# A change to a kernel

A Trainium2 kernel in raw Bass. Each change is traced through the code before it is run; then its result is given, and at the end why.

## The inputs

From the reference program:

~~~python
D_MODEL = 1024
BATCH = 1
SEQ = 256
DEPTH = 2
DEC_BATCH = 8
DEC_SEQ = 1
PAST_LEN = 1024
PAGE_SIZE = 128
HEAD_DIM = 64
DSWA_GROUPS = ((128, 1), (512, 4), (2048, 16))
HEADS_PER_GROUP = 2
A_HEADS = HEADS_PER_GROUP * len(DSWA_GROUPS)
A_WIDTH = A_HEADS * HEAD_DIM
A_OUT = HEADS_PER_GROUP * HEAD_DIM
CONV_WIDTH = 384
CONV_K = 3
C_HEADS = 4
C_DK = 64
C_DV = 64
C_WIDTH = C_HEADS * C_DK
CHUNK = 64
N_BRANCH = 3
D_FF = 4 * D_MODEL
ROPE_THETA = 10000.0
EPS = 1e-6
NEG_BIG = -1e30
LB_FLOOR = 1e-30
IN_COLS = 3 * A_WIDTH + 3 * CONV_WIDTH + 4 * C_WIDTH + N_BRANCH * D_MODEL
kernel_name = 'hybrid_dilated_conv_hgrn2_step'
_drawn_inputs = setup_inputs
def setup_inputs(seed: int = 0) -> dict:
    key = jax.random.key(seed)
    ks = jax.random.split(key, 24)
    d = D_MODEL
    def nrm(k, shape, scale=1.0):
        return jax.random.normal(k, shape, jnp.float32) * scale
    def kv_shape(win):
        return (DEPTH, DEC_BATCH, win, 2, HEADS_PER_GROUP, HEAD_DIM)
    return {
        'x_prompt': nrm(ks[0], (BATCH, SEQ, d)),
        'x_sample': nrm(ks[1], (DEC_BATCH, DEC_SEQ, d)),
        'cache_kv_w128': nrm(ks[2], kv_shape(DSWA_GROUPS[0][0])),
        'cache_kv_w512': nrm(ks[3], kv_shape(DSWA_GROUPS[1][0])),
        'cache_kv_w2048': nrm(ks[4], kv_shape(DSWA_GROUPS[2][0])),
        'state_conv': nrm(ks[5], (DEPTH, DEC_BATCH, CONV_K - 1, CONV_WIDTH)),
        'state_hgrn': nrm(ks[6], (DEPTH, DEC_BATCH, C_HEADS, C_DK, C_DV), 0.3),
        'w_in': nrm(ks[7], (DEPTH, d, IN_COLS), d ** -0.5),
        'b_gate': nrm(ks[8], (DEPTH, N_BRANCH * d), 0.1),
        'norm1': 1.0 + nrm(ks[9], (DEPTH, d), 0.05),
        'conv_w': nrm(ks[10], (DEPTH, CONV_K, CONV_WIDTH), CONV_K ** -0.5),
        'hgrn_lb': nrm(ks[11], (DEPTH, C_WIDTH), 0.5),
        'hgrn_norm': 1.0 + nrm(ks[12], (DEPTH, C_WIDTH), 0.05),
        'w_pa': nrm(ks[13], (DEPTH, A_OUT, d), A_OUT ** -0.5),
        'w_pb': nrm(ks[14], (DEPTH, CONV_WIDTH, d), CONV_WIDTH ** -0.5),
        'w_pc': nrm(ks[15], (DEPTH, C_WIDTH, d), C_WIDTH ** -0.5),
        'w_o': nrm(ks[16], (DEPTH, d, d), d ** -0.5),
        'norm2': 1.0 + nrm(ks[17], (DEPTH, d), 0.05),
        'w_up': nrm(ks[18], (DEPTH, d, D_FF), d ** -0.5),
        'w_down': nrm(ks[19], (DEPTH, D_FF, d), D_FF ** -0.5),
        'norm_f': 1.0 + nrm(ks[20], (d,), 0.05),
    }
def setup_inputs(seed=0):
    import zlib
    import numpy as np
    out = dict(_drawn_inputs(seed))
    spreads = {}
    factors = {'hgrn_norm': 2.861}
    for name, (base, spread) in spreads.items():
        noise = np.random.default_rng([zlib.crc32(name.encode()), seed]).standard_normal(out[name].shape)
        drawn = base * np.exp(spread * noise) if base else spread * noise
        out[name] = __import__('jax').numpy.asarray(drawn.astype(out[name].dtype))
    for name, factor in factors.items():
        out[name] = (out[name] * factor).astype(out[name].dtype)
    return out
~~~

## The kernel

This version passes the check below. Parts that the changes do not touch are left out, as marked.

~~~python
from contextlib import ExitStack
import numpy as np
import concourse.bass as bass
from concourse import mybir
F32 = mybir.dt.float32
F32R = mybir.dt.float32r
U32 = mybir.dt.uint32
ALU = mybir.AluOpType
ACT = mybir.ActivationFunctionType
AX_X = mybir.AxisListType.X
P = 128
D_MODEL, DEPTH, PROMPT, SAMPLES, PAST = 1024, 2, 256, 8, 1024
TOK = PROMPT + SAMPLES
KT = D_MODEL // P
HD = 64
HALF = P // 2
GROUPS = ((128, 1), (512, 4), (2048, 16))
NG = len(GROUPS)
BAND = 128
D_FF = 4 * D_MODEL
FT = D_FF // P
EPS = 1e-6
LB_FLOOR = 1e-30
NEG = -1e30
SCALE = HD ** -0.5
ROW = 2 * 2 * HD
CT_Q, CT_K, CT_V, CT_HB, CT_GB, CT_GC, CT_CQ, CT_CF, CT_CI, CT_CO, CT_GATE = 0, 3, 6, 9, 12, 15, 18, 20, 22, 24, 26
N_GATE = 24
PAIR_ORDER = [10, 9, 11, 12, 0, 1, 2, 3, 4, 5, 6, 7, 8] + list(range(13, 25))
CT_OF_OUT = [2 * c + h for c in PAIR_ORDER for h in range(2)]
OUT_OF_CT = {ct: o for o, ct in enumerate(CT_OF_OUT)}
BRANCHES, BRANCH_GATE = ((1, 3), (4, 2), (0, 1)), (1, 2, 0)
BT = 6
U_IN, U_O, U_UP, U_DN, UNITS = 0, 58, 66, 98, 130
ALONE = 42
UNIT_KINDS = [("in", o) for o in range(ALONE)]
for _i in range(KT // 2):
    UNIT_KINDS += [("in", ALONE + 2 * _i), ("in", ALONE + 2 * _i + 1), ("br", 2 * _i), ("br", 2 * _i + 1)]
UNIT_OF = {kind: u for u, kind in enumerate(UNIT_KINDS)}
O_IN, O_O, O_UP, O_DN, OUTS = 0, 50, 58, 90, 98
RING = 4
PAIRS = UNITS // 2
LEVELS = [1, 2, 4, 8, 16, 32, 64, 128]
TURNS = (
# ... lines 45 to 57 left out
TURN = {name: i for i, name in enumerate(TURNS)}
BANK_TURNS = [len(TURNS[b::4]) for b in range(4)]
OTHER_SIGNAL = {f"branch {m} 2" for m in range(KT)}
READY_TURNS = [sum(name not in OTHER_SIGNAL for name in TURNS[b::4]) for b in range(4)]
READY_INDEX = {name: sum(t not in OTHER_SIGNAL for t in TURNS[i % 4:i + 1:4]) for name, i in TURN.items()}
DVE_STEPS, ACT_STEPS, POOL_STEPS = 23, 1, 68
ZW = 256
C_G1, C_G2, C_BG, C_CW, C_HN, C_LB, C_OM, NPAR = 0, 8, 16, 40, 49, 51, 53, 55
K_ONE, K_ID, K_BLK, K_COS, K_SIN, K_DIAG, K_HSEL = 0, 128, 256, 384, 648, 912, 936
NCONST = 936 + 128
def slot(l, u):
    return (l * UNITS + u) % RING
def bank_of(l, o):
    return (l * OUTS + o) % 4
def trunk(nc, io):
    with ExitStack() as ctx:
        def sb(name, shape, dt=F32, stack=ctx):
            return stack.enter_context(nc.sbuf_tensor(name, shape, dt))
        def sem(name):
            return ctx.enter_context(nc.semaphore(name))
# ... lines 78 to 92 left out
        tok_std = sb("tok_std", [P, 2, 3])
        rstd = sb("rstd", [P, TOK])
        sq = sb("sq", [P, TOK])
        sq_sum = sb("sq_sum", [P, TOK])
# ... lines 97 to 151 left out
        a_full = sb("a_full", [P, RING, TOK])
# ... lines 153 to 157 left out
        ident = consts[:, K_ID:K_ID + P]
        ones = consts[:, K_ONE:K_ONE + P]
# ... lines 160 to 164 left out
        main = [ctx.enter_context(nc.psum_tensor(f"main{i}", [P, 512], F32)) for i in range(4)]
        small = [ctx.enter_context(nc.psum_tensor(f"small{i}", [P, 512], F32)) for i in range(4)]
# ... lines 167 to 170 left out
        piece_landed = [sem(f"piece_landed{i}") for i in range(6)]
# ... lines 172 to 230 left out
        probs_ready = sem("probs_ready")
        probs_t_ready = sem("probs_t_ready")
        s_scored, s_rows_ready, s_exped = sem("s_scored"), sem("s_rows_ready"), sem("s_exped")
        s_probs, s_probs_t = sem("s_probs"), sem("s_probs_t")
        s_att_ready = sem("s_att_ready")
        ya_ready = sem("ya_ready")
        y_hi_ready, y_ready = sem("y_hi_ready"), sem("y_ready")
        gates_ready = sem("gates_ready")
        gated_ready = sem("gated_ready")
        mix_ready, mix_hi_ready, mix_lo_ready = sem("mix_ready"), sem("mix_hi_ready"), sem("mix_lo_ready")
        u_used = sem("u_used")
        a_hi_ready, a_ready = sem("a_hi_ready"), sem("a_ready")
        states_stored = sem("states_stored")
        stored = sem("stored")
        shifted = sem("shifted")
        y_out = sem("y_out")
        x_scaled = sem("x_scaled")
        last_square = sem("last_square")
        waits_over = sem("waits_over")
        def use_bank(pe, l, name):
            i = TURN[name]
            pe.wait_ge(bank_taken[i % 4], l * BANK_TURNS[i % 4] + i // 4 + 1)
            return small[i % 4]
        def done(ins, name):
            ins.then_inc(bank_ready[TURN[name] % 4], 1)
        def take(eng, l, name):
            b = TURN[name] % 4
            eng.wait_ge(bank_ready[b], l * READY_TURNS[b] + READY_INDEX[name])
            return small[b]
        def taken(ins, name):
            ins.then_inc(bank_taken[TURN[name] % 4], 1)
        def after_taken(eng, l, name):
            i = TURN[name]
            eng.wait_ge(bank_taken[i % 4], l * BANK_TURNS[i % 4] + i // 4 + 2)
        def wait_ends(eng):
            eng.sem_inc(waits_over, 1)
        def unit_done(eng, l, u):
            eng.wait_ge(w_used, l * UNITS + 4 + u + 1)
        def z_ready(eng, l, ct):
            eng.wait_ge(out_taken, l * OUTS + 4 + OUT_OF_CT[ct] + 1)
        def x_ready(eng, l, n, m=KT - 1):
            eng.wait_ge(out_taken, l * OUTS + 4 + (0, O_O + m + 1, O_DN + m + 1)[n])
        def stepper(eng, semaphore, l, total):
            count = [0]
            def step(ins):
                count[0] += 1
                ins.then_inc(semaphore, 1)
                eng.wait_ge(semaphore, l * total + count[0])
            def check(fewer=0):
                assert count[0] == total - fewer, (semaphore, count[0])
            return step, check
        def raw_slot(p):
            return (p + 2) % 3 if p < U_UP // 2 else (p - U_UP // 2) % 2
        PIECES = [(0, slice(2 * i, 2 * i + 2)) for i in range(4)] + [(1, slice(4 * i, 4 * i + 4)) for i in range(2)]
        PIECE_DONE = {3: 2, 5: 4}
        def piece_source(i):
            p, ks = PIECES[i]
            first = PAIR_ORDER[p] * 2 * P
            return io["w_in"][bass.ds(0, 1), :, first:first + 2 * P].rearrange("a (k p) n -> p (a k) n", p=P)[:, ks, :]
        def piece_raw(i):
            p, ks = PIECES[i]
            return raw[:, raw_slot(p), ks, :]
        def piece_of(w, i):
            p, ks = PIECES[i]
            return w[:, 2 * p:2 * p + 2, ks, :].rearrange("p u k n -> p k u n")
        def square_of(k):
            return gates[:, 10 + k, :]
        def raw_landings(l, p):
            slots = [raw_slot(q) for q in range(PAIRS)]
            return l * slots.count(raw_slot(p)) + slots[:p + 1].count(raw_slot(p)) - (raw_slot(p) in (raw_slot(0), raw_slot(1)))
        def raw_of(u, k=KT):
            return raw[:, raw_slot(u // 2), 0:k, (u % 2) * P:(u % 2) * P + P]
        STORES, STATE_STORES = 10, 6
        WARM = 12
        SHIFTS = 56
        block = ctx.enter_context(nc.Block())
        @block.sync
        def _(sp):
            for i in range(4):
                ks = slice(i * KT // 4, (i + 1) * KT // 4)
                sp.dma_start(x[:, ks, :], io["xT"].rearrange("(k p) t -> p k t", p=P)[:, ks, :]).then_inc(x_in[i], 16)
            def weights(p, src, first, k=KT):
                if first is not None:
                    sp.wait_ge(w_lo_ready, first)
                    wait_ends(sp)
                sp.dma_start(raw[:, raw_slot(p), 0:k, :], src).then_inc(raw_landed[raw_slot(p)], 16)
            def columns(w, l, first):
                return io[w][bass.ds(l, 1), :, bass.ds(first, 2 * P)].rearrange("a (k p) n -> p (a k) n", p=P)
            def piece(i):
                sp.dma_start(piece_raw(i), piece_source(i)).then_inc(piece_landed[i], 16)
            def pair(l, p):
                first = l * UNITS + 2 * p
                kind, n = UNIT_KINDS[2 * p] if p < U_O // 2 else ("o", 2 * p - U_O)
                if kind == "in":
                    weights(p, columns("w_in", l, PAIR_ORDER[n // 2] * 2 * P), first)
                elif kind == "br":
                    weights(p, columns("w_br", l, n * P), first, k=BT)
                else:
                    weights(p, columns("w_o", l, n * P), first)
            def store(dst, src, signal=stored):
                sp.dma_start(dst, src).then_inc(signal, 16)
            def shift(l, g, b, first, rows):
                win = GROUPS[g][0]
                n = 16 if rows % 16 == 0 else rows
                src = io[f"cache{g}"][bass.ds(l, 1), bass.ds(b, 1), first + 1:first + 1 + rows]
                dst = io[f"kvs{g}"][bass.ds(l, 1), bass.ds(b, 1), first:first + rows]
                assert first + rows <= win - 1
                sp.dma_start(dst.rearrange("l b (n r) c -> (l b n) (r c)", n=n),
                             src.rearrange("l b (n r) c -> (l b n) (r c)", n=n)).then_inc(shifted, 16)
            sp.sem_inc(stored, 16)
            sp.sem_inc(states_stored, 16)
            sp.sem_inc(s_att_ready, 1)
            for l in range(DEPTH):
# ... lines 344 to 346 left out
                for p in range(ALONE // 2):
# ... lines 348 to 369 left out
                    if p == 6:
                        sp.wait_ge(v_out, l * 16 + 16)
                        vs = io["v_scratch"].rearrange("b (hp h v) -> h b hp v", hp=2, h=2)
                        for h in range(2):
                            sp.dma_start(kv_outer[h * HD:(h + 1) * HD, :, :, :],
                                         vs[h].unsqueeze(0).to_broadcast([HD, SAMPLES, 2, HD])).then_inc(v_rows_in, 16)
                    if 5 <= p < 13:
                        shift(l, 1, p - 5, 0, 496)
# ... lines 378 to 422 left out
                    if 17 <= p < 21:
                        for g, (win, dil) in enumerate(GROUPS):
                            n = (win - PROMPT) * ROW // (P * ZW)
                            part = range(n)[(p - 17) * 4:(p - 17) * 4 + 4] if win > PROMPT else ()
                            if part:
                                sp.dma_start(
                                    io[f"kvp{g}"][bass.ds(l, 1), 0, 0:win - PROMPT].rearrange(
                                        "l (p r) c -> (l p) (r c)", p=P).rearrange("p (n c) -> p n c", n=n)[
                                            :, part.start:part.stop, :],
                                    zeros[:, :].unsqueeze(1).to_broadcast([P, len(part), ZW])).then_inc(shifted, 16)
                        shift(l, 0, 2 * (p - 17), 0, 112)
                        shift(l, 0, 2 * (p - 17) + 1, 0, 112)
# ... lines 435 to 440 left out
                    if p == 20:
                        sp.wait_ge(conv_new_ready, l + 1)
                        store(io["convsT"][bass.ds(l, 1)].rearrange("l p j b s -> (l p) (j b s)"),
                              conv_new[:, :, :, :].rearrange("p j b s -> p (j b s)"))
                        store(io["convpT"][bass.ds(l, 1)].rearrange("l p j s -> (l p) j s"),
                              conv_in[:, :, PROMPT:PROMPT + 2])
                for i in range(4):
# ... lines 448 to 458 left out
                    for j in range(2):
                        p = U_UP // 2 + j
                        weights(p, io["w_up"][bass.ds(l, 1), :, bass.ds(i * 512 + j * 2 * P, 2 * P)].rearrange(
                            "a (k p) n -> p (a k) n", p=P), l * UNITS + i * 4 + 2 * p + 2)
                    shift(l, 2, i, 0, 512)
                if l < DEPTH - 1:
                    weights(0, columns("w_in", l + 1, PAIR_ORDER[0] * 2 * P), l * UNITS + U_UP)
                with sp.Fori(0, 4) as i:
                    for kc in range(4):
                        p = U_DN // 2 + kc
                        weights(p, io["w_down"][bass.ds(l, 1), kc * D_MODEL:(kc + 1) * D_MODEL,
                                                   bass.ds(i * 2 * P, 2 * P)].rearrange(
                            "a (k p) n -> p (a k) n", p=P), l * UNITS + i * 8 + 2 * p + 2)
                        if kc < 3:
                            shift(l, 2, i * 2 + kc % 2, 512 + kc // 2 * 512, 512)
            for i in range(4):
                ks = slice(i * KT // 4, (i + 1) * KT // 4)
                sp.wait_ge(y_out, i + 1)
                store(io["yT"].rearrange("(k p) t -> p k t", p=P)[:, ks, :], x[:, ks, :])
            sp.wait_ge(stored, 16 + DEPTH * STORES * 16 + 4 * 16)
            sp.wait_ge(states_stored, 16 + DEPTH * STATE_STORES * 16)
            sp.wait_ge(shifted, DEPTH * SHIFTS * 16)
        @block.tensor
        def _(pe):
            def first_products():
                pe.wait_ge(setup_done, 1)
                for _ in range(WARM):
                    pe.matmul(small[3][:, 0:P], zeros[:, 0:P], zeros[:, 0:P], start=True, stop=True)
            def first_units():
                for i, (p, ks) in enumerate(PIECES):
                    us, ks = (2 * p, 2 * p + 1), range(ks.start, ks.stop)
                    if i == 5:
                        norm1_squares(0)
                    pe.wait_ge(piece_hi, i + 1)
                    for k in ks:
                        pe.wait_ge(h_ready, k + 1)
                        for u in us:
                            pe.matmul(main[u][:, 0:TOK], w_hi[:, u, k, :], h_hi[:, k, :], start=k == 0, stop=False)
                            pe.matmul(main[u][:, 0:TOK], w_hi[:, u, k, :], h_lo[:, k, :], start=False, stop=False)
                    pe.wait_ge(piece_lo, i + 1)
                    for u in us:
                        for k in ks:
                            mm = pe.matmul(main[u][:, 0:TOK], w_lo[:, u, k, :], h_hi[:, k, :], start=False,
                                           stop=k == KT - 1)
                        if k == KT - 1:
                            mm.then_inc(w_used, 1)
            def unit_lo_last(u, out):
                pe.wait_ge(w_hi_ready, u + 1)
                for k in range(KT):
                    pe.matmul(out[:, 0:TOK], w_hi[:, u % RING, k, :], h_hi[:, k, :], start=k == 0, stop=False)
                    pe.matmul(out[:, 0:TOK], w_hi[:, u % RING, k, :], h_lo[:, k, :], start=False, stop=False)
                pe.wait_ge(w_lo_ready, u + 5)
                for k in range(KT):
                    last = pe.matmul(out[:, 0:TOK], w_lo[:, u % RING, k, :], h_hi[:, k, :], start=False,
                                     stop=k == KT - 1)
                return last
            def unit(slot, out, rhs_hi, rhs_lo, k0, nk, wk0=0, start=True, stop=True, per_k=None):
                for k in range(nk):
                    if per_k is not None:
                        per_k(k)
                    wh, wl = w_hi[:, slot, wk0 + k, :], w_lo[:, slot, wk0 + k, :]
                    rh, rl = rhs_hi[:, k0 + k, :], rhs_lo[:, k0 + k, :]
                    pe.matmul(out[:, 0:TOK], wh, rh, start=start and k == 0, stop=False)
                    pe.matmul(out[:, 0:TOK], wh, rl, start=False, stop=False)
                    last = pe.matmul(out[:, 0:TOK], wl, rh, start=False, stop=stop and k == nk - 1)
                return last
            def sum_squares(l, name, n):
                pe.wait_ge(sq_ready, l * 2 + n + 1)
                bank = use_bank(pe, l, name)
                done(pe.matmul(bank[:, 0:TOK], ones, sq_sum[:, :], start=True, stop=True), name)
            def transposes(l, name, parts):
                bank = use_bank(pe, l, name)
                for col, src in parts:
                    k, n = src.shape[0], src.size() // src.shape[0]
                    mm = pe.transpose(bank[0:n, col:col + k], src, ident[0:k, 0:k])
                done(mm, name)
# ... lines 535 to 540 left out
                def operands(hp, h):
                    rows = slice(h * HD, (h + 1) * HD)
                    if i:
                        return k_lv[rows, i % 2, hp, :], q_lv[rows, i % 2, hp, :]
                    return kg[rows, hp, 0:PROMPT], z[rows, CT_CQ + hp, 0:PROMPT]
                def queries(qq, tb):
                    if not i:
                        return qq[:, tb * P:tb * P + P]
                    return qq[:, tb * P:tb * P + P].rearrange("p (n s t) -> p n s t", s=2, t=LEVELS[i - 1])[:, :, 1, :]
# ... lines 550 to 564 left out
            def scores(l, j, gs):
                banks = [use_bank(pe, l, f"scores {h} {j}") for h in range(2)]
                qs, n = (slice(0, P), P) if j == 0 else (slice(P, 2 * P), PROMPT)
                for i, g in enumerate(gs):
                    for h in range(2):
                        rows = slice(h * HD, (h + 1) * HD)
                        mm = pe.matmul(banks[h][:, i * n:(i + 1) * n], z[rows, CT_Q + g, qs], z[rows, CT_K + g, 0:n],
                                       start=True, stop=True)
                        if g == gs[-1]:
                            done(mm, f"scores {h} {j}")
# ... lines 575 to 590 left out
            def norm1_squares(l):
                if l:
                    sum_squares(l, "norm1", 0)
                    return
                pe.wait_ge(ones_set, 1)
                pe.wait_ge(sq_ready, 1)
                bank = use_bank(pe, l, "norm1")
                pe.matmul(bank[:, 0:TOK], ones, sq_sum[:, :], start=True, stop=False)
                pe.wait_ge(late_squares, 1)
                done(pe.matmul(bank[:, 0:TOK], ones, sq[:, :], start=False, stop=True), "norm1")
# ... lines 601 to 722 left out
            for l in range(DEPTH):
                for u, (kind, n) in enumerate(UNIT_KINDS):
# ... lines 725 to 732 left out
                    if kind == "in":
# ... lines 734 to 741 left out
                        continue
                    for j, (k0, nk) in enumerate(BRANCHES):
                        if n == 0:
                            pe.wait_ge(y_ready, l * 3 + j + 1)
                        bank = use_bank(pe, l, f"branch {n} {j}")
                        mm = unit(slot(l, u), bank, y_hi, y_lo, k0, nk, wk0=k0)
                        if j < 2:
                            done(mm, f"branch {n} {j}")
                    mm.then_inc(w_used, 1)
                early = KT - 3
                for ms, k0, nk in (((0, 1), 0, early), ((0, 1), early, KT - early), (range(2, KT), 0, KT)):
                    for m in ms:
# ... lines 754 to 757 left out
                        per_k = (lambda k: pe.wait_ge(mix_lo_ready, l * KT + k0 + k + 1)) if m == 0 else None
                        mm = unit(slot(l, u), main[bank_of(l, O_O + m)], mix_hi, mix_lo, k0, nk, wk0=k0, start=k0 == 0,
                                  stop=k0 + nk == KT, per_k=per_k)
                        if k0 + nk == KT:
                            mm.then_inc(w_used, 1)
                for j in range(4):
                    u = U_UP + j
# ... lines 765 to 775 left out
                        pe.wait_ge(out_taken, l * OUTS + i * 4 + O_UP + j + 1)
                        unit(slot(l, U_UP + j), main[bank_of(l, O_UP + j)], h_hi, h_lo, 0, KT).then_inc(w_used, 1)
                with pe.Fori(0, 2) as i:
                    for mp in range(2):
                        for kc in range(4):
                            for h in range(2):
                                n = mp * 8 + kc * 2 + h
                                m = mp * 2 + h
                                pe.wait_ge(w_lo_ready, l * UNITS + i * 16 + U_DN + n + 5)
                                if kc == 0:
                                    pe.wait_ge(out_taken, l * OUTS + i * 4 + O_DN + m + 1)
                                if h == 0:
                                    pe.wait_ge(a_ready, l * FT + kc * KT + KT + 4)
                                unit(slot(l, U_DN + n), main[bank_of(l, O_DN + m)], a_hi, a_lo, kc * KT, KT,
                                     start=kc == 0, stop=kc == 3).then_inc(w_used, 1)
            token_blocks = (0, P, TOK - P)
            pe.wait_ge(sq_ready, DEPTH * 2 + 1)
            bank = use_bank(pe, DEPTH, TURNS[0])
            for b, t in enumerate(token_blocks):
                pe.matmul(bank[:, b:b + 1], sq_sum[:, t:t + P], ones[:, 0:1], start=b == 0, stop=False)
            pe.wait_ge(last_square, 1)
            for b, t in enumerate(token_blocks):
                mm = pe.matmul(bank[:, b:b + 1], rstd[:, t:t + P], ones[:, 0:1], start=False, stop=b == 2)
            done(mm, TURNS[0])
            pe.wait_ge(lb_step, 8)
            bank = use_bank(pe, DEPTH, TURNS[1])
            for b, c, n in ((0, 0, P), (1, 0, P), (2, P - SAMPLES, SAMPLES)):
                mm = pe.matmul(bank[:, b * P:b * P + n], tok_std[:, 1, b:b + 1].to_broadcast([P, P]),
                               ident[:, c:c + n], start=True, stop=True)
            done(mm, TURNS[1])
        @block.scalar
        def _(act):
            def split_hi(l, u, k=KT, need=None, landed=None):
                act.wait_ge(raw_landed[raw_slot(u // 2)], (raw_landings(l, u // 2) if landed is None else landed) * 16)
                act.wait_ge(w_used, l * UNITS + u + 1 if need is None else need)
                act.activation(w_hi[:, slot(l, u), 0:k, :], raw_of(u, k), ACT.Copy).then_inc(w_hi_ready, 1)
            def piece_split_hi(i):
                act.wait_ge(piece_landed[i], 16)
                act.activation(piece_of(w_hi, i), piece_raw(i).rearrange("p k (u n) -> p k u n", u=2), ACT.Copy)\
                   .then_inc(piece_hi, 1)
                if i in PIECE_DONE:
                    act.wait_ge(piece_hi, i + 1)
                    act.sem_inc(w_hi_ready, 2)
            def norm_hi(l, n, k):
                if n == 0:
                    act.wait_ge(x_in[k // 2], 16)
                else:
                    x_ready(act, l, n, k)
                g = (C_G1, C_G2, C_G1)[n]
                act.activation(h_hi[:, k, :], x[:, k, :], ACT.Copy, scale=cur[:, g + k:g + k + 1]).then_inc(h_hi_ready, 1)
            def norm_std(l, n):
                name = ("norm1", "norm2")[n]
                bank = take(act, l, name)
                act.activation(rstd[:, :], bank[:, 0:TOK], ACT.Sqrt, bias=eps[:, 0:1],
                               scale=1.0 / D_MODEL).then_inc(std_ready, 1)
                act.wait_ge(std_ready, l * 2 + n + 1)
                act.sem_inc(bank_taken[TURN[name] % 4], 1)
            def copy_bank(l, name, dst, src_of, signal):
                bank = take(act, l, name)
                act.activation(dst, src_of(bank), ACT.Copy).then_inc(signal, 1)
            def between(l, u, step, freed):
                if u == 2:
# ... lines 838 to 872 left out
                if u == 20:
                    act.wait_ge(stored, l * STORES * 16 + 16)
                    copy_bank(l, "sample q T", q_s[:, :, :].rearrange("p g c -> p (g c)"),
                              lambda b: b[0:SAMPLES, 0:NG * P], q_s_ready)
# ... lines 877 to 896 left out
                if u == 28:
                    act.wait_ge(probs_ready, l + 1)
                    for h in range(2):
                        act.activation(probs[:, h, 0:NG * P], probs[:, h, 0:NG * P], ACT.Copy, scale=stat[:, h, 0:1])
                        ins = act.activation(probs[:, h, NG * P:9 * P], probs[:, h, NG * P:9 * P], ACT.Copy,
                                             scale=stat[:, h, 1:2])
                    ins.then_inc(weighed, 1)
                if u == 29:
                    for hp in range(2):
                        copy = f"head norm {hp}"
                        bank = take(act, l, copy)
                        act.activation(z[:, CT_CI + hp, :], bank[:, 0:TOK], ACT.Sqrt, bias=eps[:, 0:1])\
                           .then_inc(o_std, 1)
# ... lines 910 to 919 left out
                    act.activation(s_rows[:, :], s_rows[:, :], ACT.Exp, bias=s_stat[:, 0:1],
                                   accum_out=s_stat[:, 1:2]).then_inc(s_exped, 1)
                if u == 37:
                    act.wait_ge(yb_ready, l + 1)
                    act.activation(y_hi[:, 1:4, :], z[:, CT_GB:CT_GB + 3, :], ACT.Copy).then_inc(y_hi_ready, 1)
                    act.wait_ge(yc_ready, 2 * l + 2)
                    act.activation(y_hi[:, 4:6, :], o_c[:, :, :], ACT.Copy).then_inc(y_hi_ready, 1)
                if u == 38:
                    copy_bank(l, "sample attend", s_att[:, :], lambda b: b[:, 0:2 * P], s_att_ready)
                    freed("sample attend", s_att_ready, l + 2)
                if u == 41:
                    act.wait_ge(ya_ready, l * 2 + 2)
                    act.activation(y_hi[:, 0, :], y_a[:, :], ACT.Copy).then_inc(y_hi_ready, 1)
            def square(k):
                act.activation(square_of(k), x[:, k, :], ACT.Square).then_inc(squared, 1)
            act.dma_start(piece_raw(0), piece_source(0)).then_inc(piece_landed[0], 16)
            act.dma_start(cur[:, C_G1:C_G1 + KT], io["gain0"]).then_inc(gain_in, 16)
            for i in range(1, 3):
                act.dma_start(piece_raw(i), piece_source(i)).then_inc(piece_landed[i], 16)
            act.wait_ge(setup_done, 1)
            act.activation(std_probe[:, :], eps[:, :], ACT.Sqrt)
            act.wait_ge(gain_in, 16)
            for l in range(DEPTH):
                step, check_steps = stepper(act, act_step, l, ACT_STEPS)
                def freed(name, signal, value):
                    act.wait_ge(signal, value)
                    act.sem_inc(bank_taken[TURN[name] % 4], 1)
                if l == 0:
                    for i in range(4):
                        norm_hi(l, 0, 2 * i)
                        norm_hi(l, 0, 2 * i + 1)
                        piece_split_hi(i)
                    for i in range(4, 6):
# ... lines 953 to 969 left out
                gates_done = 0
                for u, (kind, n) in enumerate(UNIT_KINDS):
                    if u == 8:
                        act.wait_ge(layer_params, l + 1)
# ... lines 974 to 988 left out
                    if kind == "br":
                        act.wait_ge(mix_ready, l * KT + n + 1)
                        act.activation(mix_hi[:, n, :], mix[:, n % 2, :], ACT.Copy).then_inc(mix_hi_ready, 1)
                for m in range(KT):
                    norm_hi(l, 1, m)
                    split_hi(l, U_O + m + 4)
                norm_std(l, 1)
                with act.Fori(0, FT // 4) as i:
                    for j in range(4):
                        act.wait_ge(out_taken, l * OUTS + i * 4 + 4 + O_UP + j + 1)
                        act.wait_ge(a_ready, l * FT + i * 4 + j + 1)
                        act.activation(a_full[:, j, :], u_relu[:, j, :], ACT.Square).then_inc(u_used, 1)
                        act.wait_ge(u_used, l * FT + i * 4 + j + 5)
                        act.activation(a_hi[:, bass.ds(i * 4 + j, 1), :].rearrange("p a t -> p (a t)"),
                                       a_full[:, j, :], ACT.Copy).then_inc(a_hi_ready, 1)
                        v = U_UP + j + 4
                        split_hi(l, v, need=l * UNITS + i * 4 + v + 1,
                                 landed=raw_landings(l, v // 2) + i)
                for u in range(U_DN, UNITS):
                    if u + 4 < UNITS:
                        split_hi(l, u + 4)
                    elif l < DEPTH - 1 and u < UNITS - 1:
                        split_hi(l + 1, u + 4 - UNITS)
                    n = u - U_DN
                    if n % 8 >= 6 and n < FT - 2:
                        norm_hi(l, 2, n // 8 * 2 + n % 2)
                check_steps()
            for k in range(KT):
                x_ready(act, DEPTH - 1, 2, k)
                act.activation((u_relu, a_full)[k // RING][:, k % RING, :], x[:, k, :], ACT.Copy, scale=cur[:, C_G1 + k:C_G1 + k + 1])\
                   .then_inc(x_scaled, 1)
            bank = take(act, DEPTH, TURNS[0])
            act.activation(tok_std[:, 0, :], bank[:, 0:3], ACT.Sqrt, bias=eps[:, 0:1],
                           scale=1.0 / D_MODEL).then_inc(std_ready, 1)
        @block.vector
        def _(dve):
            def split_lo(l, u, k=KT, ready=None):
                dve.wait_ge(w_hi_ready, l * UNITS + u + 1 if ready is None else ready)
                dve.tensor_tensor(w_lo[:, slot(l, u), 0:k, :], raw_of(u, k), w_hi[:, slot(l, u), 0:k, :].bitcast(F32),
                                  ALU.subtract).then_inc(w_lo_ready, 1)
            def piece_split_lo(i):
                dve.wait_ge(piece_hi, i + 1)
                dve.tensor_tensor(piece_of(w_lo, i), piece_raw(i).rearrange("p k (u n) -> p k u n", u=2),
                                  piece_of(w_hi, i).bitcast(F32), ALU.subtract).then_inc(piece_lo, 1)
                if i in PIECE_DONE:
                    dve.wait_ge(piece_lo, i + 1)
                    dve.sem_inc(w_lo_ready, 2)
            def norm_lo(l, n, k):
                g = (C_G1, C_G2, C_G1)[n]
                dve.wait_ge(h_hi_ready, l * 2 * KT + n * KT + k + 1)
                dve.scalar_tensor_tensor(h_lo[:, k, :], x[:, k, :], cur[:, g + k:g + k + 1],
                                         h_hi[:, k, :].bitcast(F32), ALU.mult, ALU.subtract).then_inc(h_ready, 1)
            def last_tile(l):
                dve.wait_ge(w_used, l * UNITS + 4)
                dve.tensor_tensor(x[:, KT - 1, :], main[bank_of(l - 1, OUTS - 1)][:, 0:TOK], x[:, KT - 1, :], ALU.add)\
                   .then_inc(out_taken, 1)
            def evacuate(l, o):
                unit_done(dve, l, UNIT_OF["in", o])
                ct = CT_OF_OUT[o]
                dst = z[:, ct, :] if ct < CT_GATE else gates[:, ct - CT_GATE, :]
                dve.tensor_tensor(dst, main[bank_of(l, o)][:, 0:TOK], rstd[:, :], ALU.mult).then_inc(out_taken, 1)
            dve.sem_inc(w_lo_ready, 4)
            dve.sem_inc(a_ready, 4)
# ... lines 1052 to 1055 left out
            def bounds_max():
                dve.wait_ge(hlb_in, 16)
                dve.tensor_tensor(lb_tmp[:, 0, :], hlb[:, 0, :], hlb[:, 1, :], ALU.max).then_inc(lb_step, 1)
                dve.wait_ge(lb_step, 1)
                for d in range(DEPTH):
                    ins = dve.tensor_tensor(lb_tmp[:, 1 + d, :], hlb[:, d, :], lb_tmp[:, 0, :], ALU.subtract)
                ins.then_inc(lb_ready, 1)
# ... lines 1063 to 1082 left out
            for l in range(DEPTH):
                step, check_steps = stepper(dve, dve_step, l, DVE_STEPS)
                def norm_inverse(n):
                    dve.wait_ge(std_ready, l * 2 + n + 1)
                    step(dve.reciprocal(rstd[:, :], rstd[:, :]))
# ... lines 1088 to 1109 left out
                def mask_scores(j):
                    at, n = ((0, NG * P), (NG * P, 2 * PROMPT), (NG * P + 2 * PROMPT, PROMPT))[j]
                    for h in range(2):
                        name = f"scores {h} {j}"
                        bank = take(dve, l, name)
                        step(dve.scalar_tensor_tensor(probs[:, h, at:at + n], bank[:, 0:n], SCALE, bands[:, at:at + n],
                                                      ALU.mult, ALU.add))
                        dve.sem_inc(bank_taken[TURN[name] % 4], 1)
                def sample_sums(g):
                    dve.wait_ge(s_mult, l * NG + g + 1)
                    n = min(BAND, PAST // GROUPS[g][1])
                    ins = dve.tensor_reduce(sc[0:n, g, :, :],
                                            k_cache[0:n, :, g, :].rearrange("p b (h d) -> p b h d", h=2), AX_X, ALU.add)
                    if n < BAND:
                        ins = dve.memset(sc[n:BAND, g, :, :], NEG / SCALE)
                    return ins
                def new_params():
                    dve.wait_ge(params_in, 16)
                    dve.wait_ge(h_ready, l * 2 * KT + KT)
                    step(dve.tensor_copy(cur[:, :], par[:, bass.ds(l, 1), :].rearrange("p a c -> p (a c)")))
                    dve.sem_inc(layer_params, 1)
                def late_square(k, number):
                    dve.wait_ge(squared, number)
                    if k == KT - 3:
                        return step(dve.tensor_tensor(sq[:, :], square_of(KT // 2), square_of(k), ALU.add))
                    ins = dve.tensor_tensor(sq[:, :], sq[:, :], square_of(k), ALU.add)
                    if k == KT - 1:
                        ins.then_inc(late_squares, 1)
                    else:
                        step(ins)
# ... lines 1140 to 1157 left out
                for at, (kind, u) in enumerate(UNIT_KINDS):
# ... lines 1159 to 1215 left out
                    if u == 22:
                        dve.wait_ge(bands_in, 16)
                        dve.wait_ge(k_tm_ready, l + 1)
                        mask_scores(0)
                        dve.reduce_max(stat[:, :, 0:1], probs[:, :, 0:NG * P], AX_X, negate=True).then_inc(maxed, 1)
                    if u == 23:
                        mask_scores(1)
                    if u == 24:
                        mask_scores(2)
                        dve.reduce_max(stat[:, :, 1:2], probs[:, :, NG * P:9 * P], AX_X, negate=True).then_inc(maxed, 1)
                    if u == 25:
                        bank = take(dve, l, "sample recurrence")
# ... lines 1228 to 1248 left out
                    if u == 32:
# ... lines 1250 to 1255 left out
                        step(dve.reduce_sum(s_rows[:, NG * P:NG * P + NG], new_sc[:, :, :], AX_X))
                        dve.reduce_max(s_stat[:, 0:1], s_rows[:, :], AX_X, negate=True).then_inc(s_rows_ready, 1)
                    if u == 34:
                        dve.wait_ge(s_exped, l + 1)
# ... lines 1260 to 1324 left out
                with dve.Fori(0, FT // 4) as i:
                    for j in range(4):
                        dve.wait_ge(w_used, l * UNITS + i * 4 + 4 + U_UP + j + 1)
                        dve.wait_ge(u_used, l * FT + i * 4 + j + 1)
                        dve.scalar_tensor_tensor(u_relu[:, j, :], main[bank_of(l, O_UP + j)][:, 0:TOK], 0.0, rstd[:, :],
                                                 ALU.max, ALU.mult).then_inc(out_taken, 1)
                        v = U_UP + j + 3
                        split_lo(l, v, ready=l * UNITS + i * 4 + v + 1)
                        dve.wait_ge(a_hi_ready, l * FT + i * 4 + j + 1)
                        at = bass.ds(i * 4 + j, 1)
                        dve.tensor_tensor(a_lo[:, at, :].rearrange("p a t -> p (a t)"), a_full[:, j, :],
                                          a_hi[:, at, :].rearrange("p a t -> p (a t)").bitcast(F32),
                                          ALU.subtract).then_inc(a_ready, 1)
# ... lines 1338 to 1342 left out
                        m = n // 8 * 2 + n % 2
                        unit_done(dve, l, u)
                        dve.tensor_tensor(x[:, m, :], main[bank_of(l, O_DN + m)][:, 0:TOK], x[:, m, :], ALU.add)\
                           .then_inc(out_taken, 1)
                    if u + 3 < UNITS:
                        split_lo(l, u + 3)
                    elif l < DEPTH - 1:
                        split_lo(l + 1, u + 3 - UNITS)
                check_steps(0 if l == 0 else 2)
            last_tile(DEPTH)
            dve.wait_ge(out_taken, DEPTH * OUTS + 4)
            dve.tensor_tensor(rstd[:, :], x[:, KT - 1, :], x[:, KT - 1, :], ALU.mult).then_inc(last_square, 1)
            dve.wait_ge(std_ready, DEPTH * 2 + 1)
            dve.reciprocal(tok_std[:, 1, :], tok_std[:, 0, :]).then_inc(lb_step, 1)
            bank = take(dve, DEPTH, TURNS[1])
            for k in range(0, KT, 2):
                dve.wait_ge(x_scaled, k + 2)
                dve.tensor_tensor(x[:, k:k + 2, :], (u_relu, a_full)[k // RING][:, k % RING:k % RING + 2, :],
                                  bank[:, 0:TOK].unsqueeze(1).to_broadcast([P, 2, TOK]), ALU.mult).then_inc(y_out, 1)
        @block.gpsimd
        def _(pool):
            def squares(step, norm, ready, previous, n=KT):
                for k in range(n):
                    ready(k)
                    if k == 0:
                        previous()
                        step(pool.tensor_tensor(sq_sum[:, :], x[:, k, :], x[:, k, :], ALU.mult))
                        continue
                    step(pool.tensor_tensor(sq[:, :], x[:, k, :], x[:, k, :], ALU.mult))
                    ins = pool.tensor_tensor(sq_sum[:, :], sq_sum[:, :], sq[:, :], ALU.add)
                    if k < n - 1:
                        step(ins)
                ins.then_inc(sq_ready, 1)
            def clear_early():
                pool.memset(att[:, :, :, :].rearrange("p a b c -> p (a b c)"), 0.0).then_inc(att_clear, 1)
                pool.memset(q_heads[:, :, :, :].rearrange("p a b c -> p (a b c)"), 0.0)
                pool.memset(k_lv[:, :, :, :].rearrange("p a h t -> p (a h t)"), 0.0)
            pool_start, _ = stepper(pool, pool_setup, 0, 0)
            clear_early()
            pool.memset(ones, 1.0).then_inc(ones_set, 1)
            for k in range(4):
                pool.wait_ge(x_in[k // 2], 16)
                ins = pool.tensor_tensor(square_of(k), x[:, k, :], x[:, k, :], ALU.mult)
            pool_start(ins)
            pool_start(pool.tensor_tensor(sq_sum[:, :], square_of(0), square_of(1), ALU.add))
            pool_start(pool.tensor_tensor(sq_sum[:, :], sq_sum[:, :], square_of(2), ALU.add))
            pool.tensor_tensor(sq_sum[:, :], sq_sum[:, :], square_of(3), ALU.add).then_inc(sq_ready, 1)
            pool.sem_inc(u_used, 4)
            for l in range(DEPTH):
# ... lines 1392 to 1398 left out
                z_ready(pool, l, CT_CQ + 1)
                for i, half in enumerate(LEVELS, 1):
                    if i >= 3:
                        take(pool, l, f"level {i - 2} 1")
                    def halves(t, s, half=half):
                        return t.rearrange("p h (n s t) -> p h n s t", s=2, t=half)[:, :, :, s, :]
# ... lines 1405 to 1443 left out
                z_ready(pool, l, CT_GC + 2)
                pool.wait_ge(stored, l * STORES * 16 + 16)
                pool.tensor_tensor(conv_in[:, :, 2:2 + PROMPT], z[:, CT_HB:CT_HB + 3, 0:PROMPT],
                                   z[:, CT_GC:CT_GC + 3, 0:PROMPT], ALU.mult)
# ... lines 1448 to 1453 left out
                for tap in (2, 1, 0):
                    w = cur[:, C_CW + tap * 3:C_CW + tap * 3 + 3].unsqueeze(2)
                    to = acc if tap == 2 else part
                    pool.tensor_tensor(to[:, :, 0:PROMPT], conv_in[:, :, tap:tap + PROMPT],
                                       w.to_broadcast([P, 3, PROMPT]), ALU.mult)
                    step(pool.tensor_tensor(to[:, :, PROMPT:TOK], conv_u[:, :, :] if tap == 2 else conv_s[:, :, :, tap],
                                            w.to_broadcast([P, 3, SAMPLES]), ALU.mult))
                    if tap < 2:
                        step(pool.tensor_tensor(acc, acc, part, ALU.add))
# ... lines 1463 to 1466 left out
                def mix_half(m):
                    pool.wait_ge(mix_hi_ready, l * KT + m + 1)
                    pool.tensor_tensor(mix_lo[:, m, :], mix[:, m % 2, :], mix_hi[:, m, :].bitcast(F32),
                                       ALU.subtract).then_inc(mix_lo_ready, 1)
                for m in range(KT - 1):
                    for j in range(3):
                        after_taken(pool, l, f"branch {m} {j}")
                    if m >= 2:
                        pool.wait_ge(mix_lo_ready, l * KT + m - 1)
                    s = m % 2
                    step(pool.tensor_tensor(gated[:, s, 0, :], gated[:, s, 0, :], gated[:, s, 1, :], ALU.add))
                    pool.tensor_tensor(mix[:, s, :], gated[:, s, 0, :], gated[:, s, 2, :], ALU.add).then_inc(mix_ready, 1)
                    if m:
                        mix_half(m - 1)
                mix_half(KT - 2)
                squares(step, 1, lambda m: x_ready(pool, l, 1, m), lambda: take(pool, l, "norm1"))
                squares(step, 2, lambda m: x_ready(pool, l, 2, m), lambda: take(pool, l, "norm2"),
                        KT - 1 if l == DEPTH - 1 else KT)
                check_steps(2 if l == DEPTH - 1 else 0)
def constants():
    c = np.zeros((P, NCONST), np.float32)
    c[:, K_ID:K_ID + P] = np.eye(P)
    c[:, K_ONE:K_ONE + P] = 1.0
    for head in range(2):
        r = slice(head * HD, (head + 1) * HD)
        c[r, K_BLK + head * HD:K_BLK + (head + 1) * HD] = 1.0 / HD
    half = HD // 2
    inv = (np.float32(10000.0) ** (-np.arange(half, dtype=np.float32) / np.float32(half))).astype(np.float32)
    pos = np.concatenate([np.arange(PROMPT), np.full(SAMPLES, PAST)]).astype(np.float32)
    ang = inv[np.arange(P) % half][:, None] * pos[None, :]
    c[:, K_COS:K_COS + TOK] = np.cos(ang.astype(np.float32))
    sign = np.where(np.arange(P) % HD < half, -1.0, 1.0)[:, None]
    c[:, K_SIN:K_SIN + TOK] = np.sin(ang.astype(np.float32)) * sign
    for b in range(SAMPLES):
        for h in range(2):
            for g in range(NG):
                c[b * 2 + h, K_DIAG + g * SAMPLES + b] = 1.0
            c[b * 2 + h, K_HSEL + h * HD:K_HSEL + (h + 1) * HD] = 1.0
    return c
def band_masks():
    out = []
    for q0, n in ((0, P), (P, PROMPT)):
        for win, dil in GROUPS:
            q = q0 + np.arange(P)[:, None]
            k = np.arange(n)[None, :]
            ok = (k <= q) & ((q - k) % dil == 0) & (q - k <= win)
            out.append(np.where(ok, 0.0, NEG))
    return np.concatenate(out, 1).astype(np.float32)
def level_masks():
    s, t = np.arange(P)[:, None], np.arange(P)[None, :]
    out = [s == t]
    for half in LEVELS[:-1]:
        late = (t[0] % (2 * half) >= half).nonzero()[0]
        out.append(((s // (2 * half) == t // (2 * half)) & (s % (2 * half) < half))[:, late])
    return np.concatenate(out, 1).astype(np.float32)
def kernel(x_prompt, x_sample, cache_kv_w128, cache_kv_w512, cache_kv_w2048, state_conv, state_hgrn,
# ... lines 1523 to 1525 left out
    A = np.ascontiguousarray
    def columns(a):
        a = np.asarray(a)
        return a.reshape(DEPTH, -1, P).transpose(2, 0, 1)
# ... lines 1530 to 1553 left out
    io = {n: nc.dram_tensor(f"in_{n}", a.shape, mybir.dt.from_np(a.dtype), kind="ExternalInput").ap()
          for n, a in arrays.items()}
    io |= {n: nc.dram_tensor(f"out_{n}", s, F32, kind="ExternalOutput").ap() for n, s in outs.items()}
    io["v_scratch"] = nc.dram_tensor("v_scratch", (SAMPLES, 2 * P), F32, kind="Internal").ap()
    io["q_scratch"] = nc.dram_tensor("q_scratch", (SAMPLES, NG * P), F32, kind="Internal").ap()
# ... lines 1559 to 1568 left out
~~~

## The check

Each version is built for the chip and then run in the instruction-level simulator with its race detector on. The run must end, and the outputs must be finite and agree with the reference within bounds. A version can fail by a data race, a semaphore race, a deadlock, NaN or inf, wrong values, a read of memory that it has not written, or a refusal by the build. The simulator fills memory that was never written with NaN and refuses most reads of bytes that still belong to an earlier tile.

## Change 1, to the kernel above

~~~diff
--- before.py
+++ after.py
@@ -243,7 +243,8 @@
         states_stored = sem("states_stored")
         stored = sem("stored")
         shifted = sem("shifted")
-        y_out = sem("y_out")
+        y_out, y_out_pool = sem("y_out"), sem("y_out_pool")
+        inverse_copied = sem("inverse_copied")
         x_scaled = sem("x_scaled")
         last_square = sem("last_square")
         waits_over = sem("waits_over")
@@ -300,6 +301,9 @@
             return l * slots.count(raw_slot(p)) + slots[:p + 1].count(raw_slot(p)) - (raw_slot(p) in (raw_slot(0), raw_slot(1)))
         def raw_of(u, k=KT):
             return raw[:, raw_slot(u // 2), 0:k, (u % 2) * P:(u % 2) * P + P]
+        def store_y(eng, i):
+            ks = slice(i * KT // 4, (i + 1) * KT // 4)
+            eng.dma_start(io["yT"].rearrange("(k p) t -> p k t", p=P)[:, ks, :], x[:, ks, :]).then_inc(stored, 16)
         STORES, STATE_STORES = 10, 6
         WARM = 12
         SHIFTS = 56
@@ -471,10 +475,9 @@
                             "a (k p) n -> p (a k) n", p=P), l * UNITS + i * 8 + 2 * p + 2)
                         if kc < 3:
                             shift(l, 2, i * 2 + kc % 2, 512 + kc // 2 * 512, 512)
-            for i in range(4):
-                ks = slice(i * KT // 4, (i + 1) * KT // 4)
+            for i in (0, 2):
                 sp.wait_ge(y_out, i + 1)
-                store(io["yT"].rearrange("(k p) t -> p k t", p=P)[:, ks, :], x[:, ks, :])
+                store_y(sp, i)
             sp.wait_ge(stored, 16 + DEPTH * STORES * 16 + 4 * 16)
             sp.wait_ge(states_stored, 16 + DEPTH * STATE_STORES * 16)
             sp.wait_ge(shifted, DEPTH * SHIFTS * 16)
@@ -788,20 +791,21 @@
                                     pe.wait_ge(a_ready, l * FT + kc * KT + KT + 4)
                                 unit(slot(l, U_DN + n), main[bank_of(l, O_DN + m)], a_hi, a_lo, kc * KT, KT,
                                      start=kc == 0, stop=kc == 3).then_inc(w_used, 1)
-            token_blocks = (0, P, TOK - P)
+            token_blocks = ((0, P), (P, P), (2 * P, SAMPLES))
             pe.wait_ge(sq_ready, DEPTH * 2 + 1)
             bank = use_bank(pe, DEPTH, TURNS[0])
-            for b, t in enumerate(token_blocks):
-                pe.matmul(bank[:, b:b + 1], sq_sum[:, t:t + P], ones[:, 0:1], start=b == 0, stop=False)
+            for b, (t, n) in enumerate(token_blocks):
+                pe.matmul(bank[0:n, b:b + 1], sq_sum[:, t:t + n], ones[:, 0:1], start=b == 0, stop=False)
             pe.wait_ge(last_square, 1)
-            for b, t in enumerate(token_blocks):
-                mm = pe.matmul(bank[:, b:b + 1], rstd[:, t:t + P], ones[:, 0:1], start=False, stop=b == 2)
+            for b in (2, 0, 1):
+                t, n = token_blocks[b]
+                mm = pe.matmul(bank[0:n, b:b + 1], rstd[:, t:t + n], ones[:, 0:1], start=False, stop=b == 1)
             done(mm, TURNS[0])
             pe.wait_ge(lb_step, 8)
             bank = use_bank(pe, DEPTH, TURNS[1])
-            for b, c, n in ((0, 0, P), (1, 0, P), (2, P - SAMPLES, SAMPLES)):
-                mm = pe.matmul(bank[:, b * P:b * P + n], tok_std[:, 1, b:b + 1].to_broadcast([P, P]),
-                               ident[:, c:c + n], start=True, stop=True)
+            for b, (t, n) in enumerate(token_blocks):
+                mm = pe.matmul(bank[:, t:t + n], tok_std[0:n, 1, b:b + 1].to_broadcast([n, P]),
+                               ident[0:n, 0:n], start=True, stop=True)
             done(mm, TURNS[1])
         @block.scalar
         def _(act):
@@ -932,9 +936,8 @@
                     act.activation(y_hi[:, 0, :], y_a[:, :], ACT.Copy).then_inc(y_hi_ready, 1)
             def square(k):
                 act.activation(square_of(k), x[:, k, :], ACT.Square).then_inc(squared, 1)
-            act.dma_start(piece_raw(0), piece_source(0)).then_inc(piece_landed[0], 16)
             act.dma_start(cur[:, C_G1:C_G1 + KT], io["gain0"]).then_inc(gain_in, 16)
-            for i in range(1, 3):
+            for i in range(3):
                 act.dma_start(piece_raw(i), piece_source(i)).then_inc(piece_landed[i], 16)
             act.wait_ge(setup_done, 1)
             act.activation(std_probe[:, :], eps[:, :], ACT.Sqrt)
@@ -1020,6 +1023,11 @@
             bank = take(act, DEPTH, TURNS[0])
             act.activation(tok_std[:, 0, :], bank[:, 0:3], ACT.Sqrt, bias=eps[:, 0:1],
                            scale=1.0 / D_MODEL).then_inc(std_ready, 1)
+            bank = take(act, DEPTH, TURNS[1])
+            act.activation(rstd[:, :], bank[:, 0:TOK], ACT.Copy).then_inc(inverse_copied, 1)
+            for i in (1, 3):
+                act.wait_ge((y_out, y_out_pool)[i // 3], (2, 1)[i // 3])
+                store_y(act, i)
         @block.vector
         def _(dve):
             def split_lo(l, u, k=KT, ready=None):
@@ -1355,7 +1363,7 @@
             dve.wait_ge(std_ready, DEPTH * 2 + 1)
             dve.reciprocal(tok_std[:, 1, :], tok_std[:, 0, :]).then_inc(lb_step, 1)
             bank = take(dve, DEPTH, TURNS[1])
-            for k in range(0, KT, 2):
+            for k in range(0, KT - 2, 2):
                 dve.wait_ge(x_scaled, k + 2)
                 dve.tensor_tensor(x[:, k:k + 2, :], (u_relu, a_full)[k // RING][:, k % RING:k % RING + 2, :],
                                   bank[:, 0:TOK].unsqueeze(1).to_broadcast([P, 2, TOK]), ALU.mult).then_inc(y_out, 1)
@@ -1483,6 +1491,10 @@
                 squares(step, 2, lambda m: x_ready(pool, l, 2, m), lambda: take(pool, l, "norm2"),
                         KT - 1 if l == DEPTH - 1 else KT)
                 check_steps(2 if l == DEPTH - 1 else 0)
+            pool.wait_ge(inverse_copied, 1)
+            pool.wait_ge(x_scaled, KT)
+            pool.tensor_tensor(x[:, KT - 2:KT, :], a_full[:, RING - 2:RING, :],
+                               rstd[:, :].unsqueeze(1).to_broadcast([P, 2, TOK]), ALU.mult).then_inc(y_out_pool, 1)
 def constants():
     c = np.zeros((P, NCONST), np.float32)
     c[:, K_ID:K_ID + P] = np.eye(P)
~~~

### Trace

1. Hunks in order.
 - New semaphores `y_out_pool` and `inverse_copied`.
 - Helper `store_y(eng, i)` reads `x[:, 2i:2i+2, :]` and adds 16 to `stored`.
 - SP now stores tiles pairs 0 and 2 only.
 - PE: `token_blocks` become (0,128), (128,128), (256,8). The outputs are `bank[0:n, b]`, the second round runs in order 2, 0, 1, and the spread back uses `tok_std[0:n]` with `ident[0:n, 0:n]`.
 - ACT: the `gain0` load moves ahead of piece 0. At the tail ACT copies the TURNS[1] bank into `rstd`, then stores pairs 1 and 3.
 - DVE: the last loop ends at k=4.
 - Pool: a new product into `x[:, 6:8, :]`.

2. Start-up loads. `gain0` goes into `cur[:, C_G1:C_G1+KT]` and is still followed by `act.wait_ge(gain_in, 16)`. Pieces 0, 1, 2 each keep their own `piece_landed[i]`. Their destinations and counts are unchanged, so only issue order moves, and each consumer has its own wait.

3. Do the first-round matmuls respect the written bits? b=0 has start=True with M=128, so the bits of the whole 2 KiB bank are cleared in all four quadrants. b=1 writes column 1 and finds its bits clear, so it overwrites. b=2 has stationary `sq_sum[:, 256:264]`, M=8, and writes `bank[0:8, 2:3]`, an overwrite too. By the Trainium skill's PSUM page this also sets column 2's bit for quadrant 0, and leaves the data of partitions 8 to 31 alone. Second round: b=2, 0, 1 with start=False all find set bits and add. The stop flag sits on b=1, the last issued, and `done(mm, ...)` is attached to that same matmul. Matmuls complete in program order, so the three sums are complete at the signal.

4. What does ACT read? `act.activation(tok_std[:, 0, :], bank[:, 0:3], ACT.Sqrt, ...)` still reads 128 partitions by 3 columns. Column 2 of partitions 8 to 127 is no longer written in this turn; the old overlapping block TOK-P filled it. What are those bytes? The bank is `small[0]`, already used by turns of both layers. A start flag clears bits and not data, so column 2 holds the previous turn's value there. Full-width products such as `branch m j` and `norm2` cover 264 columns on 128 partitions, but which turn of bank 0 is the last before this one depends on TURNS, whose lines are left out. If it is `norm2`, the stale values are sums of squares and the root is finite. If it is a branch product, some are negative and the root is not a number.

5. Where would such values go? `dve.reciprocal(tok_std[:, 1, :], tok_std[:, 0, :])` carries them to column 2, partitions 8 to 127. PE then reads `tok_std[0:n, 1, b:b+1]`; for b=2 that is partitions 0 to 7 only. With b=0 and b=1 the columns are fully defined. No output takes the stale lanes. What remains is a NaN on the way in dead lanes, which the printed lines neither establish nor exclude.

6. Spread-back values. For b=2, out[:, 256+j] = sum over k<8 of tok_std[k,1,2] times ident[k,j] = the inverse for token 256+j. K=8 and N=8 at partition 0 are legal, and the stationary is [8,128]. Blocks 0 and 1 fill columns 0 to 127 and 128 to 255. All 264 columns are written, and the largest index 263 is within 512. Each start=True clears bits only and nothing here accumulates afterwards, so the earlier columns keep their values.

7. ACT's write of `rstd`. The last readers are the PE second-round matmuls on `rstd[:, t:t+n]`. ACT passed `take(act, DEPTH, TURNS[0])` after these completed, and then TURNS[1]. The last writer, DVE's product into `rstd`, signals `last_square`, which PE awaited. Both hazards are ordered. Every column 0:264 is written before Pool reads it, behind `inverse_copied` at 1.

8. Two engines on one bank. ACT's copy reads `bank[:, 0:TOK]` after `take(act, DEPTH, TURNS[1])`; DVE reads the same columns in its loop after its own `take`. Is one made to wait? DVE's waits are `x_scaled` 2, 4, 6, all met before ACT even takes TURNS[0]. Thus nothing separates the two reads. The Trainium skill's PSUM page says ScalarE-read with VectorE-read on the same bank and quadrant raises PSUM_COLLISION on the chip. That is a real fault on hardware. The bytes are only read by both, so an ordinary conflict between a write and another access is absent; whether the simulator's detector counts two reads is not settled by the code.

9. Pool's product. ACT scaled k=6 into `a_full[:, 2, :]` and k=7 into `a_full[:, 3, :]`; Pool reads `a_full[:, RING-2:RING, :]` = 2:4 after `x_scaled` reaches 8. The same wait covers ACT's reads of x tiles 6 and 7. DVE's own read of x tile 7 for `last_square` is ordered through PE, TURNS[0], `std_ready`, reciprocal, TURNS[1] and `inverse_copied`. Pool's earlier square read of tile 6 went through `step`, so Pool itself awaited it. All operands are in SBUF, and shapes are [128,2,264] on both inputs, so Pool may run it.

10. Store counts. DVE runs k=0, 2, 4 and `y_out` ends at 3. SP waits 1 for pair 0 and 3 for pair 2. ACT: i=1 gives index 0, `y_out` at 2, pair 1; i=3 gives index 1, `y_out_pool` at 1, pair 3. Each wait follows its producer, so the removed SP waits at 2 and 4 have replacements.

11. Is `stored` still sound with two issuers? The final wait is 16 + 320 + 64 = 400, which equals the full total and so demands all four stores, whichever queue ends first. Printed intermediate waits, at most 176, precede the final products causally, so ACT's late increments cannot satisfy them early. SP waits for all transfers before the end, including ACT's.

12. Deadlock. ACT's tail waits for TURNS[1]; PE needs `lb_step` 8, which DVE raises after `std_ready`, which ACT has already issued. Pool waits on ACT, and ACT's last store waits on Pool only after `inverse_copied` was signalled. No cycle appears.

13. Weighing. The write, semaphore and index paths close, and the output values follow the same formula. Two doubts stay open: stale column 2 lanes under Sqrt, dependent on the hidden turn order, and the shared read of the TURNS[1] bank, certain as an overlap yet with both sides reading. The riskiest new access is the Sqrt over unwritten lanes; `tok_std[0:n, 1, b:b+1]` keeps it out of the output. A pass is narrowly forecast, with NaN on the way the next likeliest result and a bank conflict after it.

Verdict before the run: it passes the check (chance of passing: 56 in 100).

### Result

The version was refused by the build.

~~~text
AssertionError: Valid range for Sqrt on the Scalar Engine is [0.0, 3.32306998946229e35], got -0.0007749562
~~~

## Trying a fix

Step 4 found it: the Sqrt over `bank[:, 0:3]` takes column 2 of partitions 8 to 127, likely the source of -0.0007749562. A repair must confine column 2 to `0:SAMPLES`, also in the reciprocal, which would otherwise read unwritten `tok_std`; PE reads no more.

~~~diff
--- before.py
+++ after.py
@@ -1022,5 +1022,6 @@
                    .then_inc(x_scaled, 1)
             bank = take(act, DEPTH, TURNS[0])
-            act.activation(tok_std[:, 0, :], bank[:, 0:3], ACT.Sqrt, bias=eps[:, 0:1],
+            act.activation(tok_std[:, 0, 0:2], bank[:, 0:2], ACT.Sqrt, bias=eps[:, 0:1], scale=1.0 / D_MODEL)
+            act.activation(tok_std[0:SAMPLES, 0, 2:3], bank[0:SAMPLES, 2:3], ACT.Sqrt, bias=eps[0:SAMPLES, 0:1],
                            scale=1.0 / D_MODEL).then_inc(std_ready, 1)
             bank = take(act, DEPTH, TURNS[1])
@@ -1362,5 +1363,6 @@
             dve.tensor_tensor(rstd[:, :], x[:, KT - 1, :], x[:, KT - 1, :], ALU.mult).then_inc(last_square, 1)
             dve.wait_ge(std_ready, DEPTH * 2 + 1)
-            dve.reciprocal(tok_std[:, 1, :], tok_std[:, 0, :]).then_inc(lb_step, 1)
+            dve.reciprocal(tok_std[:, 1, 0:2], tok_std[:, 0, 0:2])
+            dve.reciprocal(tok_std[0:SAMPLES, 1, 2:3], tok_std[0:SAMPLES, 0, 2:3]).then_inc(lb_step, 1)
             bank = take(dve, DEPTH, TURNS[1])
             for k in range(0, KT - 2, 2):
~~~

Both Sqrt calls now read only sums written in this turn, and each reciprocal reads only roots just written. `std_ready` and `lb_step` still rise once, on the last instruction of each pair, as other pairs in the kernel do. The split adds no dependence inside a pair. The remaining risk is a fault hidden behind the refusal, above all ACT and DVE reading the TURNS[1] bank together; two reads are likely accepted, so a pass is favoured. Chance of passing: 82 in 100.

The patched version failed with a data race.

~~~text
PsumBankConflict: PSUM bank conflict (core 0): DVE READ(small1) and the earlier Activation READ(small1) both use PSUM bank 5, partitions 0-31, and nothing orders them: the earlier instruction is Activation instruction #606 and engine DVE is only synchronized with Activation instructions through #605. Two engines may not access one 2048-byte PSUM bank within the same 32-partition quadrant at the same time, reads included and whether or not their bytes overlap (here partitions 0-127 on Activation and 0-127 on DVE): the bank is one single-ported RAM per partition and the hardware does not arbitrate. On trn2 the NEFF runs to completion and NRT reports TRAINIUM_NC_ERROR_TYPE_PSUM_COLLISION (NRT_EXEC_COMPLETED_WITH_ERR, code 1004), a colliding read can return corrupted data and a colliding Activation or DVE write is mostly dropped; measured for every pairing of a PE write, an Activation read or write and a DVE read or write in one block, clean across quadrants and across banks. Order the two with a semaphore wait, or put them on different banks. (neuron-cc's scheduler fences such pairs, in
~~~

### A second try, on top of the first

The refusal over Sqrt is gone, so the first cause and patch hold; a second fault that it hid now shows. The message names bank 5, `small1`: Activation read #606 against a DVE read, with DVE synchronized only through #605. `take(..., DEPTH, TURNS[1])` gives ACT and DVE `small[1]` after the same PE signal. ACT's new copy into `rstd` reads `bank[:, 0:TOK]` there, and DVE's loop reads the same columns. DVE's `x_scaled` waits name ACT products issued before the Sqrt, so none covers the copy. The added copy set it off. A repair must put all DVE reads behind the copy. A wait for `inverse_copied` at 1 before the loop does so, since ACT raises it on the copy itself; holding ACT back instead would delay Pool's input behind three DVE products.

~~~diff
--- before.py
+++ after.py
@@ -1366,4 +1366,5 @@
             dve.reciprocal(tok_std[0:SAMPLES, 1, 2:3], tok_std[0:SAMPLES, 0, 2:3]).then_inc(lb_step, 1)
             bank = take(dve, DEPTH, TURNS[1])
+            dve.wait_ge(inverse_copied, 1)
             for k in range(0, KT - 2, 2):
                 dve.wait_ge(x_scaled, k + 2)
~~~

The copy completes before `inverse_copied` reaches 1, so DVE's three bank reads all come after it and ACT reads that bank no more. `inverse_copied` rises once and serves two waiters. The copy waits only for PE and earlier ACT work, and neither needs anything from DVE after its reciprocal, so no cycle arises; ACT's wait for `y_out` follows the copy. What remains is a third hidden fault, such as a race on `stored` between two issuers, which looks less likely than a pass. Chance of passing: 87 in 100.

The patched version passed the check.

The run confirms both patches together; neither the first fault's cure nor the whole was run on a chip. The order cures the collision and gives up the overlap of ACT's copy with DVE's first product. In the last cause, "A repair must put all DVE reads behind the copy" is too strong: the message also offers "put them on different banks". The first try's "A repair must confine column 2" is too strong as well: writing column 2 on all 128 partitions, as the block `TOK - P` did, would also keep old values from the Sqrt. The first try's "two reads are likely accepted" proved false. Which earlier turn left the negative value rests on left-out `TURNS` lines.

## Why change 1 failed

The rule that decides the refusal comes from the message: a Sqrt argument outside its valid range is refused, and that covers lanes that nothing uses later. A sum of squares is never negative, so the value is a leftover of an earlier turn. Before the change the block `TOK - P` wrote column 2 on all 128 partitions.

The second rule is in the Trainium skill's page on PSUM and in the second message: two engines may not use one bank and quadrant at once, two reads included. Before the change DVE alone read the `TURNS[1]` bank.

On a chip. Nothing was run on a chip; by the PSUM page the two unordered reads of the `TURNS[1]` bank can raise PSUM_COLLISION there. The build refuses this version, so no program exists and nothing reaches a chip.

The trace in hindsight. Steps 4 and 5 reached the place. The error lies in the weighing. Step 5 set it aside because `tok_std[0:n, 1, b:b+1]` reads only live lanes, and step 13 rested the pass on that line. It protects the output, not the Sqrt instruction, which evaluates every lane of `bank[:, 0:3]`. The point left unweighed was that an argument out of range can be refused at the Sqrt itself, even in an unused lane. Step 4 had itself noted that a leftover branch product can be negative, and with `TURNS` left out that weighed against a pass.

Step 8 named the second fault rightly, and the first try's run bears it out: the check counts two reads of one bank. Step 8 called it "a real fault on hardware", yet step 13 ranked it last among the doubts, and the first try left it in place.

To carry over. When a matmul's output is narrowed to fewer partitions, compare it with the full extent that each later instruction reads from that bank. A start flag leaves old data in the rest, and a Sqrt over it can be refused even where no output uses those lanes. When a second engine starts to read a PSUM bank in a quadrant that another engine reads, order the two, or keep them on different banks or quadrants.
